# A change to a kernel

A Trainium2 kernel in raw Bass. Each change is traced through the code before it is run; then its result is given, and at the end why.

## The inputs

From the reference program:

~~~python
D_MODEL = 1024
BATCH = 1
SEQ = 1024
DEPTH = 1
SB_HEADS = 8
SB_HEAD_DIM = 64
SB_WIDTH = SB_HEADS * SB_HEAD_DIM
Q_BLOCK = 128
ML_HEADS = 4
ML_HEAD_DIM = 128
ML_WIDTH = ML_HEADS * ML_HEAD_DIM
ML_CHUNK = 64
CONV_WIDTH = 4
N_BRANCH = 2
SPLIT_SIZES = (SB_WIDTH, SB_WIDTH, SB_WIDTH, SB_WIDTH,
               ML_WIDTH, ML_WIDTH, ML_WIDTH, ML_WIDTH, ML_WIDTH,
               ML_HEADS, ML_HEADS, D_MODEL, D_MODEL)
IN_COLS = 4 * SB_WIDTH + 5 * ML_WIDTH + 2 * ML_HEADS + N_BRANCH * D_MODEL
F_GATE_OFFSET = 4 * SB_WIDTH + 5 * ML_WIDTH + ML_HEADS
DEEPNORM_ALPHA = (2.0 * DEPTH) ** 0.25
DEEPNORM_BETA = (8.0 * DEPTH) ** -0.25
LN_EPS = 1e-5
kernel_name = "hybrid_stickbreak_mlstm_deepnorm_adaln"
_drawn_inputs = setup_inputs
def setup_inputs(seed: int = 0) -> dict:
    key = jax.random.key(seed)
    ks = jax.random.split(key, 14)
    D = D_MODEL
    nrm = lambda k, shape: jax.random.normal(k, shape, jnp.float32)
    x = nrm(ks[0], (BATCH, SEQ, D))
    c = nrm(ks[1], (BATCH, D))
    w_ada = nrm(ks[2], (DEPTH, D, 3 * D)) * (0.1 * D ** -0.5)
    b_ada = 0.01 * nrm(ks[3], (DEPTH, 3 * D))
    w_in = nrm(ks[4], (DEPTH, D, IN_COLS)) * D ** -0.5
    b_in = 0.02 * nrm(ks[5], (DEPTH, IN_COLS))
    b_in = b_in.at[:, F_GATE_OFFSET:F_GATE_OFFSET + ML_HEADS].add(
        jnp.linspace(3.0, 6.0, ML_HEADS, dtype=jnp.float32))
    conv_w = nrm(ks[6], (DEPTH, CONV_WIDTH, 2 * ML_WIDTH)) * CONV_WIDTH ** -0.5
    conv_b = 0.02 * nrm(ks[7], (DEPTH, 2 * ML_WIDTH))
    ml_norm_g = 1.0 + 0.02 * nrm(ks[8], (DEPTH, ML_WIDTH))
    w_sb_proj = nrm(ks[9], (DEPTH, SB_WIDTH, D)) * (SB_WIDTH ** -0.5 * DEEPNORM_BETA)
    w_ml_proj = nrm(ks[10], (DEPTH, ML_WIDTH, D)) * (ML_WIDTH ** -0.5 * DEEPNORM_BETA)
    w_out = nrm(ks[11], (DEPTH, D, D)) * (D ** -0.5 * DEEPNORM_BETA)
    ln_g = 1.0 + 0.02 * nrm(ks[12], (DEPTH, D))
    ln_b = 0.02 * nrm(ks[13], (DEPTH, D))
    return {"x": x, "c": c, "w_ada": w_ada, "b_ada": b_ada, "w_in": w_in, "b_in": b_in,
            "conv_w": conv_w, "conv_b": conv_b, "ml_norm_g": ml_norm_g,
            "w_sb_proj": w_sb_proj, "w_ml_proj": w_ml_proj, "w_out": w_out,
            "ln_g": ln_g, "ln_b": ln_b}
def setup_inputs(seed=0):
    import zlib
    import numpy as np
    out = dict(_drawn_inputs(seed))
    spreads = {}
    factors = {'b_ada': 8.0, 'conv_b': 8.0, 'ml_norm_g': 8.0, 'ln_g': 2.89, 'ln_b': 2.747}
    for name, (base, spread) in spreads.items():
        noise = np.random.default_rng([zlib.crc32(name.encode()), seed]).standard_normal(out[name].shape)
        drawn = base * np.exp(spread * noise) if base else spread * noise
        out[name] = __import__('jax').numpy.asarray(drawn.astype(out[name].dtype))
    for name, factor in factors.items():
        out[name] = (out[name] * factor).astype(out[name].dtype)
    return out
~~~

## The kernel

This version passes the check below. Parts that the changes do not touch are left out, as marked.

~~~python
from contextlib import ExitStack
import concourse.bass as bass
from concourse import mybir
ALU = mybir.AluOpType
ACT = mybir.ActivationFunctionType
F32 = mybir.dt.float32
F32R = mybir.dt.float32r
P = 128
D = 1024
S = 1024
KT = D // P
HALF = 512
W_SB = 512
W_ML = 512
NH = W_ML // P
NC = S // P
SB_SCALE = 64 ** -0.5
ML_SCALE = 128 ** -0.5
ALPHA = 2.0 ** 0.25
# ... lines 20 to 25 stand in the diff
OFF_GSB = OFF_IF + 2 * NH
OFF_GML = OFF_GSB + D
ROW_B = 0
ROW_GSB = 36
ROW_GML = 44
ROW_CW = 52
ROW_CB = 84
ROW_NG = 92
ROW_ADA = 96
ROW_C = 120
JOB_MM = 3 * KT * 2
PRO_JOBS = 5
JOBS = ["mlk", "mlq", "mlv", "mlo", "mlz", "sbq", "sbk", "sbv", "sbz"]
JOBS_LAST = JOBS[:5] + ["gml0", "gsb0", "gsb1", "gsb2"]
NJ = len(JOBS)
GATE_0 = 3
J_GATES = PRO_JOBS + NH * NJ
J_MERGE = J_GATES + KT - GATE_0
J_OUT = J_MERGE + 3 * KT - 1
C_GATES, C_MERGE = 2 * J_GATES, 2 * J_MERGE
def merge_job(m, r):
    return m * 3 + (J_MERGE - 1 + r)
def merge_chunk(m, q):
    return m * 4 + (C_MERGE - 2 + q)
def merge_slot(u, q):
    return (u * 4 + (C_MERGE - 2 + q)) % 3
SLOTS = [(tb, part) for tb in range(NC) for part in range(1 if tb < 4 else 2)]
NS = len(SLOTS)
def keys(s):
    tb, part = SLOTS[s]
    if tb < 4:
        return 0, (tb + 1) * P
    return (0, HALF) if part else (HALF, (tb + 1) * P)
def n_keys(s):
    lo, hi = keys(s)
    return hi - lo
def diagonal(s):
    return SLOTS[s][1] == 0
def continues(s):
    return SLOTS[s][1] == 1
def closes(s):
    return s + 1 == NS or not continues(s + 1)
def caps(s):
# ... lines 69 to 97 left out
class Chain:
    def __init__(self, eng, semaphore):
        self.eng, self.semaphore, self.base, self.k, self.i, self.per = eng, semaphore, 0, 0, 0, 0
    def enter(self, i, per):
        self.i, self.per, self.k = i, per, 0
    def leave(self, rounds, where):
        assert self.k == self.per, (where, self.k, self.per)
        self.base, self.k, self.i, self.per = self.base + rounds * self.per, 0, 0, 0
    def mark(self, instruction):
        self.k += 1
        instruction.then_inc(self.semaphore, 1)
    def wait(self):
        self.eng.wait_ge(self.semaphore, self.i * self.per + (self.base + self.k))
    def __call__(self, instruction):
        self.mark(instruction)
        self.wait()
def build_kernel(nc, x, c, w_ada, b_ada, w_in, b_in, conv_w, conv_b, ml_norm_g, w_sb_proj, w_ml_proj, w_out,
                 ln_g, ln_b, out):
    ysb_dram = nc.dram_tensor("ysb_scratch", (NH, P, S), F32, kind="Internal").ap()
    bm_dram = nc.dram_tensor("bm_scratch", (NH, S), F32, kind="Internal").ap()
    yml_dram = nc.dram_tensor("yml_scratch", (NH, P, S), F32, kind="Internal").ap()
    w_in_v = w_in[0].rearrange("(k p) c -> p k c", p=P)
    w_ada_v = w_ada[0].rearrange("(k p) c -> p k c", p=P)
    w_sbp_v = w_sb_proj[0].rearrange("(k p) c -> p k c", p=P)
    w_mlp_v = w_ml_proj[0].rearrange("(k p) c -> p k c", p=P)
    w_out_v = w_out[0].rearrange("(k p) c -> p k c", p=P)
    x_v = x[0].rearrange("(t p) d -> p t d", p=P)
    out_v = out[0].rearrange("(t p) d -> p t d", p=P)
    with ExitStack() as ctx:
        def sb(name, shape, dt=F32, to=None):
            return (to or ctx).enter_context(nc.sbuf_tensor(name, shape, dt))
        def sem(name):
            return ctx.enter_context(nc.semaphore(name))
        bank = [ctx.enter_context(nc.psum_tensor(f"bank{n}", [P, HALF], F32)) for n in range(8)]
        proj_ps, z_ps, y_ps, misc_ps = bank[0:2], bank[2:4], bank[4], bank[5:8]
        hH = sb("hH", [P, KT, S], F32R)
        hL = sb("hL", [P, KT, S], F32R)
        w_raw = sb("w_raw", [P, 3, 4, P])
        wH = sb("wH", [P, 3, 4, P], F32R)
        wL = sb("wL", [P, 3, 4, P], F32R)
        cols = sb("cols", [P, P])
        ncols = sb("ncols", [P, P])
        silu_c = sb("silu_c", [P, KT])
        r_bias = sb("r_bias", [P, 1])
        ident = sb("ident", [P, P])
        ones = sb("ones", [P, P])
        stat_out = sb("stat_out", [P, 2, 2, 6])
        small = sb("small", [P, 48])
        loop = ExitStack()
        lt = lambda name, shape, dt=F32: sb(name, shape, dt, loop)
# ... lines 148 to 154 stand in the diff
        bm = lt("bm", [P, S])
        sig = lt("sig", [P, S])
        inner = ExitStack()
        it = lambda name, shape, dt=F32: sb(name, shape, dt, inner)
        qH, qL = it("qH", [P, S], F32R), it("qL", [P, S], F32R)
        kH, kL = it("kH", [P, S], F32R), it("kL", [P, S], F32R)
        v_tok = it("v_tok", [P, NC, P])
        g_cur = it("g_cur", [P, S])
        ez = [[it(f"ez{b}{h}", [P, HALF]) for h in range(2)] for b in range(2)]
        rem = [[it(f"rem{b}{h}", [P, HALF]) for h in range(2)] for b in range(2)]
        at_sb = [it(f"at{h}", [P, HALF]) for h in range(2)]
        y_stage = it("y_stage", [P, HALF])
        conv_in = it("conv_in", [P, 4 + S])
        m_q, m_k = it("m_q", [P, S]), it("m_k", [P, S])
        m_vraw = it("m_vraw", [P, S])
        m_gate = it("m_gate", [P, S])
        m_ktok = it("m_ktok", [P, NC, P])
        m_vtok = it("m_vtok", [P, NC, P + 1])
        m_num = it("m_num", [P, NC, P + 1])
        m_w = it("m_w", [P, NC, P])
        m_state = it("m_state", [P, P + 1])
        m_s = it("m_s", [P, P])
        m_tmp = it("m_tmp", [P, P + 1])
        h_tok = it("h_tok", [P, 4, NC])
        h_dec = it("h_dec", [P, NC])
        h_col = it("h_col", [P, 56])
        stat = it("stat", [P, NC, 6])
        mv = it("mv", [P, NC, 2])
        inner.close()
        pro = ExitStack()
        pt = lambda name, shape, dt=F32: sb(name, shape, dt, pro)
        x_rows = pt("x_rows", [P, NC, D])
        a_raw = pt("a_raw", [P, 4, D])
        a_acc = pt("a_acc", [P, 2, D])
        prm = pt("prm", [P, P])
        mod = pt("mod", [P, 2, KT])
        xT = pt("xT", [P, KT, S])
        pro.close()
        rows_ctx = ExitStack()
        rt = lambda name, shape, dt=F32: sb(name, shape, dt, rows_ctx)
        r_i, r_f, r_e = rt("r_i", [P, S]), rt("r_f", [P, S]), rt("r_e", [P, S])
        r_b, r_m, r_q = rt("r_b", [P, S]), rt("r_m", [P, S]), rt("r_q", [P, S])
# ... lines 197 to 200 left out
        after = ExitStack()
        at = lambda name, shape, dt=F32: sb(name, shape, dt, after)
        sigm = at("sigm", [P, S])
        yT = at("yT", [P, KT, S])
        m_prod = at("m_prod", [P, HALF])
        raw = at("raw", [P, 2, D])
        g_acc = at("g_acc", [P, D])
        merge = ExitStack()
        mt = lambda name, shape, dt=F32: sb(name, shape, dt, merge)
        ybH = [mt("ysbH", [P, NH, S], F32R), mt("ymlH", [P, NH, S], F32R)]
        ybL = [mt("ysbL", [P, NH, S], F32R), mt("ymlL", [P, NH, S], F32R)]
        stage = mt("stage", [P, 2, S])
        merge.close()
        yH = at("yH", [P, 2, KT, P], F32R)
        yL = at("yL", [P, 2, KT, P], F32R)
        x_in = at("x_in", [P, 2, D])
        res = at("res", [P, 2, D])
        gate1, lng, lnb = at("gate1", [P, D]), at("lng", [P, D]), at("lnb", [P, D])
        after.close()
        params_in, x_rows_in, bias_in = sem("params_in"), sem("x_rows_in"), sem("bias_in")
        a_in = [sem(f"ada_in{n}") for n in range(4)]
        w_in_s = [sem(f"weights_in{n}") for n in range(3)]
        consts = sem("consts_made")
        cols_done, c_exp, silu_done = sem("cols_done"), sem("c_exp"), sem("silu_done")
        ada_used, ada_done, mod_done = sem("ada_used"), sem("ada_done"), sem("mod_done")
        h_full, hH_done, hL_done = sem("h_full"), sem("hH_done"), sem("hL_done")
        rows_zero, rows_in, f_ln = sem("rows_zero"), sem("rows_in"), sem("f_ln")
        q_rows, q_exp, tok_done = sem("q_rows"), sem("q_exp"), sem("tok_done")
        wH_done, wL_done = sem("wH_done"), sem("wL_done")
        w_first_used = sem("w_first_used")
        filled = [sem(f"proj_filled{h}") for h in range(2)]
        drained = [sem(f"proj_drained{h}") for h in range(2)]
        m_filled = [sem(f"misc_filled{n}") for n in range(2)]
        m_drained = [sem(f"misc_drained{n}") for n in range(2)]
        bm_made, bm_out, bm_in = sem("bm_made"), sem("bm_out"), sem("bm_in")
        dec_filled, dec_drained = sem("dec_filled"), sem("dec_drained")
        sig_exp, sig_capped, sig_log, sig_done = sem("sig_exp"), sem("sig_capped"), sem("sig_log"), sem("sig_done")
        sig_used, g_made = sem("sig_used"), sem("g_made")
        o_capped, o_log, z_sum, m_gate_done = sem("o_capped"), sem("o_log"), sem("z_sum"), sem("m_gate_done")
        two = lambda name: [sem(f"{name}{h}") for h in range(2)]
        z_done, ex_done, ez_capped = two("z_done"), two("ex_done"), two("ez_capped")
        ln_done, rem_done = two("ln_done"), two("rem_done")
        scan_done, a_done = two("scan_done"), two("a_done")
        at_filled, at_out, pv_done = two("at_filled"), two("at_out"), two("pv_done")
        y_staged, y_stored = sem("y_staged"), sem("y_stored")
# ... lines 246 to 252 stand in the diff
        dve_step = sem("dve_step")
        y_in, yb_H, yb_L = [sem("y_in0"), sem("y_in1")], sem("yb_H"), sem("yb_L")
        raw_in, g_acc_step = [sem("gate_rows_in0"), sem("gate_rows_in1")], sem("g_acc_step")
        wo_in = [sem(f"w_out_in{n}") for n in range(7)]
        free = sem("loop_over")
        woH_done, woL_done = sem("woH_done"), sem("woL_done")
        g_capped, g_log, g_done = sem("gate_capped"), sem("gate_log"), sem("gate_sigmoid")
        yT_done, yH_done, yL_done, bc_in = sem("yT_done"), sem("yH_done"), sem("yL_done"), sem("broadcast_in")
        x_tile_in = [sem("x_tile_in0"), sem("x_tile_in1")]
        stored = [sem("stored0"), sem("stored1")]
        out_done, gate_done = sem("out_done"), sem("gate_done")
        nbias_done, normed = sem("mean_rstd_done"), sem("normed")
        block = ctx.enter_context(nc.Block())
        M_PRO, M_PER = [10, 9], [20, 20]
        F_V, F_MK, F_MV, F_CHUNK, F_HN = 0, 1, 2, 3, 19
        def m_count(n, i, k):
            return i * M_PER[n] + (M_PRO[n] + k)
        def job(i, j):
            return i * NJ + (PRO_JOBS + j)
        def chunk(i, c_):
            return i * 2 * NJ + (2 * PRO_JOBS + c_)
        def gate_buffer(n):
            return sigm if n == 0 or n > KT else yT[:, n - 1]
        wo_buffer = [raw[:, n // 2, (n % 2) * HALF:(n % 2 + 1) * HALF] for n in range(4)] + [
            w_raw[:, merge_slot(KT - 1, q)].rearrange("p k c -> p (k c)") for q in (1, 2, 3)]
        def conv_buffer(k):
            return (m_num[:, :, 0:P], sig[:].rearrange("p (c t) -> p c t", t=P))[k]
        def halves(h):
            return slice(h * HALF, (h + 1) * HALF)
        GROUP = {"sbq": 0, "sbk": 1, "sbv": 2, "sbz": 3, "mlq": 4, "mlk": 5, "mlv": 6, "mlo": 7, "mlz": 8}
        H_NEXT, H_TAP, H_CB, H_NG, H_NEG = 9, {"q": 18, "k": 22}, {"q": 26, "k": 27}, 28, 32
        def bias_of(name, negative=False):
            n = GROUP[name] + (H_NEXT if name[:2] == "sb" else 0) + (H_NEG if negative else 0)
            return h_col[:, n:n + 1]
        @block.sync
        def _(sp):
            bi = b_in[0]
            rows = [
                (ROW_C, c[0]), (ROW_ADA, b_ada[0]), (ROW_B, bi[0:OFF_IF]),
                (ROW_GSB, bi[OFF_GSB:OFF_GSB + 2 * D]), (ROW_CB, conv_b[0]), (ROW_NG, ml_norm_g[0]),
            ]
            for row, src in rows:
# ... lines 295 to 298 left out
            for t in range(NC):
# ... lines 300 to 336 left out
                start = [fixed(m * P + OFF_GML), fixed(m * P)]
                for q, (src, n) in enumerate([(w_in_v[:, 0:4], 0), (w_in_v[:, 4:8], 0), (w_sbp_v, 1), (w_mlp_v, 1)]):
                    if first and q < 2:
                        continue
                    split = None if q == 2 and not first else fixed(merge_chunk(m, q) + ((q == 1) - 2))
                    load(merge_slot(u, q), src[:, :, bass.ds(start[n], P)], split)
            merge_loads(0, 0, True)
            with sp.Fori(0, (KT - 2) // 3) as g:
                for u in range(3):
                    merge_loads(g * 3 + (u + 1), u + 1, False)
            merge_loads(KT - 1, KT - 1, False)
            for n in range(2 * KT):
                if n < 4:
                    sp.wait_ge(g_acc_step, KT)
                elif n < 7:
                    sp.wait_ge(wL_done, merge_chunk(KT - 1, n - 3) + 1)
                else:
                    sp.wait_ge(woL_done, n - 6)
                sp.dma_start(wo_buffer[n % 7], w_out_v[:, n // 2, halves(n % 2)]).then_inc(wo_in[n % 7], 16)
            sp.wait_ge(filled[1], J_OUT)
            sp.dma_start(gate1[:], b_ada[0:1, 2 * D:3 * D].broadcast_to((P, D))).then_inc(bc_in, 16)
            sp.dma_start(lng[:], ln_g[0:1, :].broadcast_to((P, D))).then_inc(bc_in, 16)
            sp.dma_start(lnb[:], ln_b[0:1, :].broadcast_to((P, D))).then_inc(bc_in, 16)
            for q in range(2):
                sp.dma_start(x_in[:, q:q + 1], x_v[:, q:q + 1]).then_inc(x_tile_in[q], 16)
            def pair(r, last):
                fixed = (lambda v: v) if last else sp.snap
                at_ = [fixed(r * 2 + q) for q in range(4)]
                done = [fixed(r * 2 + q + 1) for q in range(2)]
                for q in range(2):
                    sp.wait_ge(out_done, done[q])
                    sp.dma_start(out_v[:, bass.ds(at_[q], 1)], res[:, q:q + 1]).then_inc(stored[q], 16)
                    if not last:
                        sp.dma_start(x_in[:, q:q + 1], x_v[:, bass.ds(at_[2 + q], 1)]).then_inc(x_tile_in[q], 16)
            with sp.Fori(0, NC // 2 - 1) as r:
                pair(r, False)
            pair(NC // 2 - 1, True)
            for q in range(2):
                sp.wait_ge(stored[q], 16 * (NC // 2))
        @block.gpsimd
        def _(pool):
            g = nc.gpsimd
            g.memset(ident[:], 0.0).then_inc(consts, 1)
            g.memset(ones[:], 1.0).then_inc(consts, 1)
            g.memset(sel_all[:], 0.0).then_inc(consts, 1)
            pool.wait_ge(consts, 3)
            g.affine_select(out=ident[:], in_=ident[:], compare_op=ALU.not_equal, fill=1.0, base=0,
# ... lines 384 to 390 stand in the diff
            pool.wait_ge(consts, 7)
            g.affine_select(out=sel_all[:], in_=sel_all[:], compare_op=ALU.not_equal, fill=1.0, base=-32,
                            pattern=[[-1, NH], [0, P]], channel_multiplier=1).then_inc(consts, 1)
            pool.dma_start(r_bias[0:2 * NH, :], b_in[0, OFF_IF:OFF_GSB].rearrange("(p a) -> p a", a=1))\
                .then_inc(bias_in, 16)
            pool.wait_ge(m_filled[0], KT + 1)
            pool.wait_ge(m_filled[1], KT)
            for z in (r_i, r_f, r_if):
                g.memset(z[:], 0.0).then_inc(rows_zero, 1)
            g.memset(r_one[:], 1.0).then_inc(rows_zero, 1)
            pool.wait_ge(rows_zero, 4)
            g.memset(r_one[:, 0:S:P], 0.0).then_inc(rows_zero, 1)
            pool.wait_ge(drained[1], 1)
            for q in range(4):
                pool.dma_start(r_f[32 * q:32 * q + NH, :], r_if[NH:2 * NH, :]).then_inc(rows_in, 16)
                pool.dma_start(r_i[32 * q:32 * q + NH, :], r_if[0:NH, :]).then_inc(rows_in, 16)
            pool.wait_ge(bm_made, 1)
            pool.dma_start(bm_dram[:, :], bm[0:NH, :]).then_inc(bm_out, 16)
            def weights_of(i, s):
                w = n_keys(s)
                for h in range(2):
                    e, r = ez[s % 2][h][:, 0:w], rem[s % 2][h][:, 0:w]
                    pool.wait_ge(scan_done[h], i * NS + s + 1)
                    g.tensor_tensor(e, e, r, ALU.mult).then_inc(a_done[h], 1)
            with pool.Fori(0, NH - 1) as i:
                for s in range(NS):
                    weights_of(i, s)
            for s in range(NS):
                weights_of(NH - 1, s)
            pool.wait_ge(free, 1)
            pool.wait_ge(y_stored, 16 * (2 * NH + 1))
            pool.wait_ge(yml_stored, 16 * (NH + 1))
            def load_y(n):
                if n >= 2:
                    pool.wait_ge(yb_L, n - 1)
                pool.dma_start(stage[:, n % 2], (ysb_dram if n < NH else yml_dram)[n % NH]).then_inc(y_in[n % 2], 16)
            def load_gate_rows(k):
                if k >= 2:
                    pool.wait_ge(g_acc_step, k - 1)
                pool.dma_start(raw[:, k % 2], w_ada_v[:, k, 2 * D:3 * D]).then_inc(raw_in[k % 2], 16)
            for n in range(NH):
                load_y(2 * n)
                load_y(2 * n + 1)
                load_gate_rows(2 * n)
                load_gate_rows(2 * n + 1)
            with pool.Fori(1, NC // 2) as r:
                for q in range(2):
                    pool.wait_ge(yH_done, r * 2 + q + 1)
                    g.tensor_tensor(yL[:, q], yT[:, :, bass.ds(r * 2 * P + q * P, P)], yH[:, q], ALU.subtract)\
                        .then_inc(yL_done, 1)
        @block.tensor
        def _(pe):
            t = nc.tensor
            def split_product(ps, lhs, rhs, k, kt, done=None):
                (aH, aL), (bH, bL) = lhs, rhs
                t.matmul(ps, aH, bH, start=k == 0, stop=False)
                t.matmul(ps, aH, bL, start=False, stop=False)
                return t.matmul(ps, aL, bH, start=False, stop=k == kt - 1)
            def project(i, lo, hi, base_job=None):
                for n in range(lo, hi):
                    j, r = divmod(n, JOB_MM)
                    half, r = divmod(r, JOB_MM // 2)
                    k, term = divmod(r, 3)
                    number = job(i, j) if base_job is None else base_job + j
                    first = chunk(i, 2 * j) if base_job is None else 2 * (base_job + j)
                    slot0 = (2 * PRO_JOBS + 2 * j if base_job is None else first) % 3
                    if half == 0 and term == 0 and k % 4 == 0:
                        pe.wait_ge(wL_done, first + (k // 4 + 1))
                    if r == 0:
                        pe.wait_ge(drained[half], number)
                    slot = (slot0 + k // 4) % 3
                    w = (wL if term == 2 else wH)[:, slot, k % 4]
                    a = (hL if term == 1 else hH)[:, k, halves(half)]
                    ins = t.matmul(proj_ps[half][:], w, a, start=(r == 0), stop=(r == JOB_MM // 2 - 1))
                    if r == JOB_MM // 2 - 1:
                        ins.then_inc(filled[half], 1)
                    elif half == 1 and r == 11:
                        ins.then_inc(w_first_used, 1)
            pe.wait_ge(consts, 4)
            pe.wait_ge(params_in, 16 * 7)
            t.transpose(misc_ps[0][:, 0:P], prm[:], ident[:]).then_inc(m_filled[0], 1)
            for f in range(2 * KT):
                half, d = divmod(f, KT)
                n = f % 2
                if d == 0:
                    pe.wait_ge(x_rows_in, 16 * NC)
                if f // 2 + (1 - n) > 0:
                    pe.wait_ge(m_drained[n], f // 2 + (1 - n))
                for q in range(4):
                    ins = t.transpose(misc_ps[n][:, q * P:(q + 1) * P], x_rows[:, 4 * half + q, d * P:(d + 1) * P],
                                      ident[:])
                ins.then_inc(m_filled[n], 1)
            for d in range(KT):
                if d == 0:
                    pe.wait_ge(ada_used, 2 * KT)
                for what in range(2):
                    col = what * KT + d
                    ins = t.matmul(z_ps[d >= ADA_FIRST][:, col:col + 1], a_acc[:, what, d * P:(d + 1) * P],
                                   ones[:, 0:1], start=True, stop=True)
                if d + 1 in (ADA_FIRST, KT):
                    ins.then_inc(ada_done, 1)
            def gate_columns():
                pe.wait_ge(q_exp, 3)
                for n in range(2):
                    pe.wait_ge(m_drained[n], M_PRO[n] - 1)
                    for q in range(4):
                        cc = 4 * n + q
                        ins = t.transpose(misc_ps[n][:, q * P:(q + 1) * P], r_q[:, cc * P:(cc + 1) * P], ident[:])
                    ins.then_inc(m_filled[n], 1)
                for h in range(NH):
                    ins = t.matmul(misc_ps[2][:, h * NC:(h + 1) * NC], sel_all[32:64, h, :],
                                   r_q[32:64, P - 1:S:P], start=True, stop=True)
                ins.then_inc(dec_filled, 1)
            for k in range(KT):
                pe.wait_ge(hL_done, k + 1)
                for n in range(2):
                    if k % 4 == 0:
                        pe.wait_ge(wL_done, 2 * n + k // 4 + 1)
                    width = P if n else 2 * NH
                    slot = (2 * n + k // 4) % 3
                    for half in range(2):
                        ps = (proj_ps if n else misc_ps)[half][0:width, :]
                        ins = split_product(ps, (wH[:, slot, k % 4, 0:width], wL[:, slot, k % 4, 0:width]),
                                            (hH[:, k, halves(half)], hL[:, k, halves(half)]), k, KT)
# ... lines 515 to 607 left out
            def iteration(i, last):
# ... lines 609 to 630 left out
                for n in range(2):
                    pe.wait_ge(hn_done, i * NC + 4 * n + 4)
# ... lines 633 to 663 left out
            for n in range(2):
                pe.wait_ge(m_drained[n], m_count(n, NH, 0))
                t.matmul(misc_ps[n][:], ones[:], g_acc[:, halves(n)], start=True, stop=True)\
# ... lines 667 to 681 left out
            with pe.Fori(1, NC // 2) as r:
# ... lines 683 to 690 left out
        def _(act):
# ... lines 692 to 879 left out
            def load_forget_row(i):
# ... lines 881 to 883 left out
                act.dma_start(m_w[:].rearrange("p c t -> p (c t)"), row.broadcast_to((P, S))).then_inc(bm_in, 16)
# ... lines 885 to 888 left out
            def place2(i, s):
                if s == 0:
                    conv_exps(i, 0)
                if s == 1:
                    conv_sigmoid(i, 0)
                    act.wait_ge(w_sum, i + 1)
                    a.activation(m_w[:], m_w[:], ACT.Exp).then_inc(w_exp, 1)
                if s == 3:
                    token_major(i, F_MV, m_vtok)
            def iteration(i, last):
# ... lines 899 to 940 left out
                act.dma_start(dst, m_w[:].rearrange("p a b -> p (a b)")).then_inc(yml_stored, 16)
# ... lines 942 to 1021 left out
            with act.Fori(0, NC // 2 - 1) as r:
                out_pair(r, False)
            out_pair(NC // 2 - 1, True)
        @block.vector
        def _(dve):
# ... lines 1027 to 1036 left out
            link(v.tensor_scalar(small[:, 0:KT], small[:, 0:KT], 1.0, None, ALU.add))
# ... lines 1038 to 1040 left out
            def ada_rows(n):
# ... lines 1042 to 1046 left out
                else:
                    dve.wait_ge(ada_used, n - 1)
                    v.scalar_tensor_tensor(out=acc, in0=a_raw[:, n % 4], scalar=silu_c[:, k:k + 1], in1=acc,
                                           op0=ALU.mult, op1=ALU.add).then_inc(ada_used, 1)
# ... lines 1051 to 1070 left out
            def mod_columns(part, lo, hi):
                dve.wait_ge(ada_done, part + 1)
                z = z_ps[part]
                v.tensor_tensor(mod[:, 0, lo:hi], z[:, lo:hi], cols[:, ROW_ADA + lo:ROW_ADA + hi], ALU.add)\
                    .then_inc(mod_done, 1)
                v.scalar_tensor_tensor(out=mod[:, 1, lo:hi], in0=z[:, KT + lo:KT + hi], scalar=1.0,
                                       in1=cols[:, ROW_ADA + KT + lo:ROW_ADA + KT + hi], op0=ALU.add, op1=ALU.add)\
# ... lines 1078 to 1080 left out
            for d in range(KT):
# ... lines 1082 to 1087 left out
                v.tensor_scalar(xT[:, d], xT[:, d], mod[:, 1, d:d + 1], mod[:, 0, d:d + 1], ALU.mult, ALU.add)\
# ... lines 1089 to 1094 left out
            def row_logs():
# ... lines 1096 to 1098 left out
                v.tensor_tensor_scan(r_b[:], r_one[:], r_f[:], 0.0, ALU.mult, ALU.add).then_inc(dve_step, 1)
                link.k += 1
                link(v.tensor_tensor_scan(r_m[:], r_f[:], r_i[:], 0.0, ALU.add, ALU.max))
            def row_columns():
# ... lines 1103 to 1108 left out
                before = by(r_m[r, :])[:, 0:NC - 1, P - 1:P].to_broadcast((32, NC - 1, P))
                v.tensor_tensor(by(r_q[r, :])[:, 1:NC], by(bm[r, :])[:, 1:NC], before, ALU.add).then_inc(q_rows, 1)
# ... lines 1111 to 1113 left out
                ends = by(bm[r, :])[:, :, P - 1:P].to_broadcast((32, NC, P))
                v.tensor_tensor(by(r_q[r, :]), by(r_e[r, :]), ends, ALU.add).then_inc(q_rows, 1)
# ... lines 1116 to 1133 left out
            v.tensor_copy(dec[:].rearrange("p c h -> p h c"),
                          misc_ps[2][:, 0:NH * NC].rearrange("p (h c) -> p h c", h=NH))\
# ... lines 1136 to 1142 left out
            link.base, link.k = link.base + link.k, 0
# ... lines 1144 to 1190 left out
            def stick_left(i, s):
                w = n_keys(s)
                for h in range(2):
# ... lines 1194 to 1199 left out
                    v.tensor_tensor_scan(back, back, ones[:, 0:1].to_broadcast((P, w)), first, ALU.mult, ALU.min)\
# ... lines 1201 to 1206 left out
            def tasks(i, lo, hi, last):
                for what, n, half in events(lo, hi):
# ... lines 1209 to 1214 left out
                            dve.wait_ge(drained[h], job(i, 3) + 1)
                        v.tensor_scalar(m_gate[:], m_gate[:], EXP_CAP, None, ALU.min).then_inc(o_capped, 1)
                    elif what == "z_cap":
                        cap_sig(i * 2 + 1)
                    elif what == "z_sum":
                        dve.wait_ge(sig_log, i * 2 + 2)
                        dve.wait_ge(o_log, i + 1)
                        v.tensor_tensor(sig[:], sig[:], m_gate[:], ALU.add).then_inc(z_sum, 1)
                    elif what == "z_mul":
                        dve.wait_ge(drained[1], job(i, 4) + 1)
                        dve.wait_ge(sig_done, i * 2 + 2)
                        v.tensor_tensor(m_gate[:], sig[:], m_vraw[:], ALU.mult).then_inc(sig_used, 1)
                        dve.wait_ge(sig_used, i * 2 + 2)
                        dve.sem_inc(m_gate_done, 1)
            def cap_sig(use):
                dve.wait_ge(sig_exp, use * 2 + 2)
                v.tensor_scalar(sig[:], sig[:], EXP_CAP, None, ALU.min).then_inc(sig_capped, 1)
            def pair_gate(i):
                dve.wait_ge(sig_done, i * 2 + 1)
                v.tensor_tensor(g_cur[:], next_g[:], sig[:], ALU.mult).then_inc(sig_used, 1)
                dve.wait_ge(sig_used, i * 2 + 1)
            def conv_sum(i, k):
                which, half = ("k", "q")[k // 2], k % 2
                dst = (m_k, m_q)[k // 2][:, halves(half)]
                tap = lambda j: h_col[:, H_TAP[which] + j:H_TAP[which] + j + 1]
                src = lambda j: conv_in[:, half * HALF + j:half * HALF + j + HALF]
                dve.wait_ge(drained[half], job(i, k // 2) + 1)
                link(v.tensor_scalar(dst, src(3), tap(3), h_col[:, H_CB[which]:H_CB[which] + 1], ALU.mult, ALU.add))
                for j in (2, 1):
                    link(v.scalar_tensor_tensor(out=dst, in0=src(j), scalar=tap(j), in1=dst, op0=ALU.mult,
                                                op1=ALU.add))
                v.scalar_tensor_tensor(out=dst, in0=src(0), scalar=tap(0), in1=dst, op0=ALU.mult, op1=ALU.add)\
                    .then_inc(conv_acc, 1)
            def conv_bound(i, k):
                dve.wait_ge(conv_exp, i * 2 + k + 1)
                v.tensor_scalar(conv_buffer(k), conv_buffer(k), EXP_CAP, None, ALU.min).then_inc(conv_cap, 1)
            def conv_silu(i, k):
                dst = (m_k, m_q)[k][:].rearrange("p (c t) -> p c t", t=P)
                dve.wait_ge(conv_sig, i * 2 + k + 1)
                v.scalar_tensor_tensor(out=dst, in0=conv_buffer(k), scalar=ML_SCALE if k else 1.0, in1=dst,
                                       op0=ALU.mult, op1=ALU.mult).then_inc(conv_done, 1)
            def chunk_weights(i):
# ... lines 1257 to 1267 stand in the diff
                    w = h_tok[:, 3, 4 * n:4 * n + 4].unsqueeze(2).to_broadcast((P, 4, P))
                    v.tensor_tensor(m_ktok[:, 4 * n:4 * n + 4], misc_ps[n][:].rearrange("p (a b) -> p a b", a=4), w,
                                    ALU.mult).then_inc(m_drained[n], 1)
# ... lines 1271 to 1277 stand in the diff
                                       in1=misc_ps[1][:, 0:P + 1], op0=ALU.mult, op1=ALU.add)\
                    .then_inc(m_drained[1], 1)
            def aggregate(cc):
                link.mark(v.bn_aggr(mv[:, cc], stat[:, cc]))
            def chunk_values(i, cc):
                dve.wait_ge(m_filled[0], m_count(0, i, F_CHUNK + 2 * cc) + 2)
                v.tensor_scalar(m_tmp[:], misc_ps[1][:, 2 * P:3 * P + 1], h_tok[:, 1, cc:cc + 1], None, ALU.mult)\
                    .then_inc(m_drained[1], 1)
                dve.wait_ge(m_drained[1], m_count(1, i, F_CHUNK + 2 * cc) + 2)
                v.tensor_tensor(m_num[:, cc], misc_ps[0][:, 2 * P:3 * P + 1], m_tmp[:], ALU.add)\
                    .then_inc(m_drained[0], 1)
                if cc:
                    aggregate(cc - 1)
                dve.wait_ge(m_drained[0], m_count(0, i, F_CHUNK + 2 * cc) + 2)
                link.mark(v.bn_stats(stat[:, cc], m_num[:, cc, 0:P]))
            def newton(y, var, tmp):
                link(v.tensor_tensor(tmp, y, y, ALU.mult))
                link(v.scalar_tensor_tensor(out=tmp, in0=var, scalar=EPS, in1=tmp, op0=ALU.add, op1=ALU.mult))
                link(v.tensor_scalar(tmp, tmp, -0.5, 1.5, ALU.mult, ALU.add))
                link(v.tensor_tensor(y, y, tmp, ALU.mult))
            def norm_head(i):
                den, rden, var, y, tmp, rr = [small[:, 8 * n:8 * n + 8] for n in range(6)]
                link(v.tensor_copy(den, m_num[:, :, P]))
                link.mark(v.scalar_tensor_tensor(out=rden, in0=den, scalar=-1.0, in1=den, op0=ALU.mult, op1=ALU.max))
                aggregate(NC - 1)
                link.wait()
                link(v.tensor_tensor(den, rden, h_tok[:, 2, :], ALU.max))
                link(v.reciprocal(rden, den))
                link(v.tensor_tensor(tmp, rden, rden, ALU.mult))
                v.tensor_tensor(var, mv[:, :, 1], tmp, ALU.mult).then_inc(var_done, 1)
                dve.wait_ge(rstd_exp, i + 1)
                newton(y, var, tmp)
                link(v.tensor_tensor(rr, y, rden, ALU.mult))
                for cc in range(NC):
                    v.tensor_scalar(m_num[:, cc, 0:P], m_num[:, cc, 0:P], mv[:, cc, 0:1], rr[:, cc:cc + 1],
                                    ALU.subtract, ALU.mult).then_inc(hn_done, 1)
            def gate_head(i):
                for n in range(2):
                    dve.wait_ge(m_gate_done, i + 1)
                    dve.wait_ge(m_filled[n], m_count(n, i, F_HN) + 1)
                    v.scalar_tensor_tensor(out=m_w[:, 4 * n:4 * n + 4].rearrange("p a b -> p (a b)"),
                                           in0=misc_ps[n][:], scalar=h_col[:, H_NG:H_NG + 1],
                                           in1=m_gate[:, halves(n)], op0=ALU.mult, op1=ALU.mult)\
                        .then_inc(m_drained[n], 1)
                for n in range(2):
                    dve.wait_ge(m_drained[n], m_count(n, i, F_HN) + 1)
            def place0(i, s):
                if s >= 4:
                    chunk_scores(i, s - 4)
            def place1(i, s):
                if s == 0:
                    conv_sum(i, 1)
                if s == 1:
                    conv_bound(i, 0)
            def place2(i, s):
                if s == 0:
                    pair_gate(i)
                if s == 1:
                    chunk_weights(i)
                    conv_sum(i, 2)
                if s == 2:
                    conv_sum(i, 3)
                    weighted_keys(i)
            def iteration(i, last):
                segs, end = segments()
                split_pair(i)
                cap_sig(i * 2)
                head_columns(i, last)
                tasks(i, -1, 24, last)
                conv_sum(i, 0)
                tasks(i, 24, PRE, last)
                for s in range(NS):
                    p0, p1, p2, p3 = segs[s]
                    place0(i, s)
                    cap_odds(i, s)
                    if s == 2:
                        conv_silu(i, 0)
                    if s == 3:
                        conv_bound(i, 1)
                    if s == 5:
# ... lines 1358 to 1365 stand in the diff
                        chunk_values(i, s - 4)
                    tasks(i, p1, p2, last)
                    place1(i, s)
                    place2(i, s)
                    tasks(i, p2, p3, last)
                norm_head(i)
                tasks(i, segs[-1][3], end, last)
                gate_y(i, 1)
                if last:
                    for g in range(C_GATES + 2, C_GATES + 5):
                        split_low(g % 3, g + 1)
                gate_head(i)
            per = 48
            with dve.Fori(0, NH - 1) as i:
                link.enter(i, per)
                iteration(i, False)
            link.leave(NH - 1, "iteration")
            link.enter(0, 0)
            iteration(NH - 1, True)
            link.base, link.k = link.base + link.k, 0
            dve.sem_inc(free, 1)
            def cap_gate(n, job_number):
                z = gate_buffer(n) if isinstance(n, int) else sigm
                for half in range(2):
                    dve.wait_ge(drained[half], job_number + 1)
                v.tensor_scalar(z[:], z[:], EXP_CAP, None, ALU.min).then_inc(g_capped, 1)
            def gate_sum(k):
                dve.wait_ge(raw_in[k % 2], 16 * (k // 2 + 1))
                if k == 0:
                    v.tensor_scalar(g_acc[:], raw[:, 0], silu_c[:, 0:1], None, ALU.mult).then_inc(g_acc_step, 1)
                else:
                    v.scalar_tensor_tensor(out=g_acc[:], in0=raw[:, k % 2], scalar=silu_c[:, k:k + 1], in1=g_acc[:],
                                           op0=ALU.mult, op1=ALU.add).then_inc(g_acc_step, 1)
                dve.wait_ge(g_acc_step, k + 1)
            def branch_low(n):
                dve.wait_ge(yb_H, n + 1)
                v.tensor_tensor(ybL[n // NH][:, n % NH], stage[:, n % 2], ybH[n // NH][:, n % NH], ALU.subtract)\
                    .then_inc(yb_L, 1)
            def freed_low(m):
                for half in range(2):
                    g = 2 * (J_GATES + m - GATE_0) + 3 + half
                    split_low(g % 3, g + 1)
            for n, m in enumerate(range(GATE_0 + 1, KT - 1)):
# ... lines 1409 to 1418 left out
            def merge_tile(m, u, first, last):
# ... lines 1420 to 1438 left out
                for half in range(2):
# ... lines 1440 to 1445 left out
                    v.tensor_tensor(row(half), row(half), m_prod[:], ALU.add).then_inc(yT_done, 1)
# ... lines 1447 to 1468 left out
            for n in range(2):
                dve.wait_ge(m_filled[n], m_count(n, NH, 0) + 1)
                h = halves(n)
                v.scalar_tensor_tensor(out=gate1[:, h], in0=misc_ps[n][:], scalar=1.0, in1=gate1[:, h],
                                       op0=ALU.add, op1=ALU.add).then_inc(gate_done, 1)
            dve.wait_ge(gate_done, 2)
            def finish_tile(r, q):
# ... lines 1476 to 1478 left out
                v.tensor_tensor(row, row, lnb[:], ALU.add).then_inc(out_done, 1)
            def norm_tile(r, q, first, last):
# ... lines 1481 to 1483 left out
                for part in ((0,), (1,)) if q and last else ((0, 1),):
# ... lines 1485 to 1493 left out
                    link(v.scalar_tensor_tensor(out=row[:, h], in0=x_in[:, q, h], scalar=ALPHA, in1=row[:, h],
                                                op0=ALU.mult, op1=ALU.add))
# ... lines 1496 to 1514 left out
            link.base, link.k = link.base + link.k, 0
            with dve.Fori(1, NC // 2 - 1) as r:
                link.enter(r - 1, 16)
                out_pair(r, False, False)
            link.leave(NC // 2 - 2, "output")
            out_pair(NC // 2 - 1, False, True)
            finish_tile(NC // 2 - 1, 1)
# ... lines 1522 to 1537 left out
~~~

## The check

Each version is built for the chip and then run in the instruction-level simulator with its race detector on. The run must end, and the outputs must be finite and agree with the reference within bounds. A version can fail by a data race, a semaphore race, a deadlock, NaN or inf, wrong values, a read of memory that it has not written, or a refusal by the build. The simulator fills memory that was never written with NaN and refuses most reads of bytes that still belong to an earlier tile. The race detector takes semaphore waits and drains, with what follows from them, as order. Queue order serves between TensorE's matmuls and transposes, except in the row-tile case below; on another engine it does not order a compute instruction's write after an earlier compute instruction's read, whatever the distance. It also counts as data races, when nothing orders them, two engines on one PSUM bank and 32-partition quadrant, reads included; two matmuls from different row tiles of one tiling mode into one bank and quadrant; and two Pool instructions in which different Q7 cores both read or both write the same 16 partitions, the cores being counted from each operand's start partition. A wait on an engine's compute instruction covers its earlier compute instructions. Most reads of SBUF or PSUM bytes last written under another tensor's name are refused, padding included.

## Change 1, to the kernel above

~~~diff
--- before.py
+++ after.py
@@ -20,6 +20,7 @@
 EPS = 1e-5
 SOFT_CAP = 30.0
 EXP_CAP = 2.0 ** 62
+BARRED = -1.0e4
 OFF_SB = [0, W_SB, 2 * W_SB, 3 * W_SB]
 OFF_ML = [4 * W_SB + n * W_ML for n in range(5)]
 OFF_IF = 4 * W_SB + 5 * W_ML
@@ -148,7 +149,7 @@
         next_q, next_k = lt("next_q", [P, S]), lt("next_k", [P, S])
         next_v, next_g = lt("next_v", [P, S]), lt("next_g", [P, S])
         earlier = lt("earlier", [P, P])
-        notbefore = lt("notbefore", [P, P])
+        barred = lt("barred", [P, P])
         sel_all = lt("sel_all", [P, NH, P])
         tok = lt("tok", [P, NC, 4, NH])
         dec = lt("dec", [P, NC, NH])
@@ -246,7 +247,7 @@
         pair_split, h_cols = sem("pair_split"), sem("h_cols_done")
         conv_acc, conv_done, conv_pad = sem("conv_acc"), sem("conv_done"), sem("conv_pad")
         conv_exp, conv_cap, conv_log, conv_sig = sem("conv_exp"), sem("conv_cap"), sem("conv_log"), sem("conv_sig")
-        w_sum, w_exp, w_mask = sem("w_sum"), sem("w_exp"), sem("w_mask")
+        w_sum, w_exp = sem("w_sum"), sem("w_exp")
         state_zero = sem("state_zero")
         var_done, rstd_ln, rstd_exp = sem("var_done"), sem("rstd_ln"), sem("rstd_exp")
         hn_done, yml_stored = sem("hn_done"), sem("yml_stored")
@@ -384,7 +385,7 @@
                             pattern=[[-1, P]], channel_multiplier=1).then_inc(consts, 1)
             g.affine_select(out=earlier[:], in_=ones[:], compare_op=ALU.is_gt, fill=0.0, base=0,
                             pattern=[[-1, P]], channel_multiplier=1).then_inc(consts, 1)
-            g.affine_select(out=notbefore[:], in_=ones[:], compare_op=ALU.is_ge, fill=0.0, base=0,
+            g.affine_select(out=barred[:], in_=sel_all[:, 0, :], compare_op=ALU.is_ge, fill=BARRED, base=0,
                             pattern=[[1, P]], channel_multiplier=-1).then_inc(consts, 1)
             g.affine_select(out=sel_all[:], in_=sel_all[:], compare_op=ALU.not_equal, fill=1.0, base=0,
                             pattern=[[-1, NH], [0, P]], channel_multiplier=1).then_inc(consts, 1)
@@ -1257,11 +1258,9 @@
                 dve.wait_ge(bm_in, i * 16 + 16)
                 u = h_tok[:, 0, :].unsqueeze(2).to_broadcast((P, NC, P))
                 link(v.tensor_tensor(m_w[:], m_w[:], u, ALU.add))
-                v.tensor_scalar(m_w[:], m_w[:], 0.0, None, ALU.min).then_inc(w_sum, 1)
-            def mask_chunk_weights(i):
-                dve.wait_ge(w_exp, i + 1)
-                v.tensor_tensor(m_w[:], m_w[:], notbefore[:].unsqueeze(1).to_broadcast((P, NC, P)), ALU.mult)\
-                    .then_inc(w_mask, 1)
+                v.scalar_tensor_tensor(out=m_w[:], in0=m_w[:], scalar=0.0,
+                                       in1=barred[:].unsqueeze(1).to_broadcast((P, NC, P)),
+                                       op0=ALU.min, op1=ALU.add).then_inc(w_sum, 1)
             def weighted_keys(i):
                 for n in range(2):
                     dve.wait_ge(m_filled[n], m_count(n, i, F_MK) + 1)
@@ -1271,7 +1270,7 @@
             def chunk_scores(i, cc):
                 dve.wait_ge(m_filled[0], m_count(0, i, F_CHUNK + 2 * cc) + 1)
                 if cc == 0:
-                    dve.wait_ge(w_mask, i + 1)
+                    dve.wait_ge(w_exp, i + 1)
                 v.tensor_tensor(m_s[:], misc_ps[0][:, 0:P], m_w[:, cc], ALU.mult).then_inc(m_drained[0], 1)
                 dve.wait_ge(m_filled[1], m_count(1, i, F_CHUNK + 2 * cc) + 2)
                 v.scalar_tensor_tensor(out=m_state[:], in0=m_state[:], scalar=h_dec[:, cc:cc + 1],
@@ -1358,8 +1357,6 @@
                         gate_y(i, 0)
                     tasks(i, p0, p1, last)
                     stick_left(i, s)
-                    if s == 2:
-                        mask_chunk_weights(i)
                     if s == 3:
                         conv_silu(i, 1)
                     if s >= 4:
~~~

### Trace

1. The hunks in diff order.
- A constant `BARRED = -1.0e4` is added.
- The loop tile `notbefore` [P, P] becomes `barred`, with the same shape and place.
- The semaphore `w_mask` is dropped.
- The Pool `affine_select` that built `notbefore` from `ones` now builds `barred` from `sel_all[:, 0, :]` with fill `BARRED`.
- `chunk_weights` ends in one `scalar_tensor_tensor` (min with 0, then add `barred`), and `mask_chunk_weights` is removed.
- `chunk_scores` waits `w_exp` at `i + 1` instead of `w_mask`.
- The call of `mask_chunk_weights` at s == 2 in the Vector iteration is removed.

2. Values of the mask. The pattern is `[[1, P]]` with `channel_multiplier=-1` and base 0, so the tested value at partition p, column t is t - p. Where it is >= 0 the element is `in_`, elsewhere it is the fill. Before, `in_` was 1.0 and the fill 0.0, giving a multiplier. Now `in_` should be 0.0 and the fill -1e4, giving an addend. For p = 5, t = 4 the sum is min(w, 0) - 1e4, whose exponential underflows to 0. For t = 5 it is min(w, 0), unchanged. The product with a 0/1 mask after the exponential equals the exponential of the barred sum. The arithmetic agrees, provided that `sel_all[:, 0, :]` is still zero when it is read.

3. Is `sel_all` zero and written at that time? `g.memset(sel_all[:], 0.0).then_inc(consts, 1)` is the third increment, and `pool.wait_ge(consts, 3)` stands before the selects. With three memsets the value 3 needs all of them, so the zeros have landed under the name `sel_all`. The read side after the memset is ordered.

4. What follows that read on the same engine? Printed in full, the Pool queue after the wait is: select on `ident` in place, select into `earlier` from `ones`, select into `barred` from `sel_all[:, 0, :]`, then `g.affine_select(out=sel_all[:], in_=sel_all[:], compare_op=ALU.not_equal, fill=1.0, base=0, ...)`. Only after this comes `pool.wait_ge(consts, 7)`. The counts fit: 3 memsets and 4 selects make 7.

5. Does anything order the last select's write of `sel_all` after the read for `barred`? The read covers columns 0 to 127 of head 0 on 128 partitions, and the write covers all NH = 4 blocks of 128 columns, head 0 included, so the bytes overlap: 128 fp32 values in each partition, 512 bytes. Between the two instructions there is no wait, no drain and no other line. The wait on 7 comes after the writer, so it cannot hold it back. The wait on 3 is met before either starts.

6. Could queue order close it? The check states that queue order serves between TensorE's matmuls and transposes, and that on another engine it does not order a compute instruction's write after an earlier compute instruction's read. The Trainium skill's GPSIMD page says also that consecutive Pool instructions are no barrier between the Q7 cores, each going on when its own share is done. Here core k reads and writes its own 16 partitions in both, so stale values on silicon are not shown by that page, but the stated detector does not count queue order. The write after the read stands unordered.

7. Did the earlier code have such a pair? There `earlier` and `notbefore` both read `ones`, which no printed Pool line writes again in this stretch, and `sel_all` was read only by its own in-place selects, the second behind the wait on 7. So the new input creates the pair. The two neighbours `earlier` and `ident` touch other tiles, and `barred` itself has one writer.

8. Does the value 4 wait of the PE, `pe.wait_ge(consts, 4)`, change? The number and order of increments on `consts` is the same as before, 3 + 4 + the final one. Nothing new there.

9. The Vector side: `chunk_weights` at s == 1 waits `bm_in`, adds u to `m_w` through `link`, which waits for its own completion, and then runs the fused operation in place. Its first read of `barred` is far behind the prologue: the Pool queue passes `consts` 7 before the row memsets and the `rows_in` loads on which `bm_made`, `bm_out` and the row columns depend. Whether the printed waits form that whole chain to the Vector engine depends partly on left-out lines. `scalar_tensor_tensor` with fp32 SBUF inputs, a scalar immediate and a zero-step broadcast in `in1` is the form that the removed `tensor_tensor` used for its operand; both start at partition 0, so quadrants agree.

10. Removal of the mask step: the ACT line waits `w_sum` at i + 1, exponentiates `m_w` and increments `w_exp`. The Vector line `dve.wait_ge(w_exp, i + 1)` at cc == 0 (s == 4) then precedes the first read of `m_w`. For i = 0 the value is 1, for i = 3 it is 4; one increment for each head. Later chunks follow on the same engine behind that wait. The rewrite of `m_w` in `gate_head` comes after the `m_drained` waits that cover the reads. No cycle appears: `w_exp` depends on `w_sum`, which depends on `chunk_weights` at s == 1, earlier in the Vector queue. The `link` count `per = 48` is untouched, since neither the old `tensor_scalar` nor the removed multiply used `link`.

11. Weighing. The arithmetic, the semaphore counts and the operands hold, and the tile sizes do not change. The one open pair is the Pool read of `sel_all[:, 0, :]` for `barred` against the immediately following in-place write of `sel_all`, with no wait between them. It lies at the start of the kernel and exists on every schedule, so a data race is the forecast first failure, ahead of anything in the head loop.

Verdict before the run: it fails with a data race (chance of passing: 4 in 100).

### Result

The version failed with a data race.

~~~text
RaceCondition: Single-core race (core 0)
WRITE(sel_all) without proper synchronization with prior op READ(sel_all) which is Pool instruction #11, but this WRITE is only synchronized with Pool instructions through #7.
Prior Instruction I-523 :  PL TensorScalarAffineSelect out=[dt.float32@barred_set:[[128, 128], [1, 128]]] in=[R[Pool_val_-971227136_524], dt.float32@sel_all_set:[[512, 128], [1, 128]]] base=0 pattern=[[1, 128]] channel_multiplier=-1 compare_op=AluOpType.is_ge fill_value=nan  update:S[consts_made]++1
Current Instruction I-526 :  PL TensorScalarAffineSelect out=[dt.float32@sel_all_set:[[512, 128], [1, 512]]] in=[R[Pool_val_1065353216_527], dt.float32@sel_all_set:[[512, 128], [1, 512]]] base=0 pattern=[[-1, 4], [0, 128]] channel_multiplier=1 compare_op=AluOpType.not_equal fill_value=nan  update:S[consts_made]++1
~~~

## Trying a fix

Step 5 found it: Pool #11 reads `sel_all[:, 0, :]` for `barred`, and the next select writes `sel_all` while synchronized only through #7. A repair must make that write wait on `consts` at 6, which is 3 memsets plus 3 selects; the wait on 7 comes too late.

~~~diff
--- before.py
+++ after.py
@@ -388,4 +388,5 @@
             g.affine_select(out=barred[:], in_=sel_all[:, 0, :], compare_op=ALU.is_ge, fill=BARRED, base=0,
                             pattern=[[1, P]], channel_multiplier=-1).then_inc(consts, 1)
+            pool.wait_ge(consts, 6)
             g.affine_select(out=sel_all[:], in_=sel_all[:], compare_op=ALU.not_equal, fill=1.0, base=0,
                             pattern=[[-1, NH], [0, P]], channel_multiplier=1).then_inc(consts, 1)
~~~

Six increments stand before the new wait and the seventh behind it, so 6 is reachable only once the read for `barred` has finished, and it cannot deadlock. The counts for the PE wait on 4 and the Pool wait on 7 stay as they were. The remaining risk is a fault that this early stop hid in the head loop, where the mask step and its earlier wait on `w_exp` are gone and some lines are left out. The printed waits there hold, so a pass is likely. Chance of passing: 90 in 100.

The patched version passed the check.

The run confirms that `pool.wait_ge(consts, 6)` clears the race and that 6 deadlocks nothing; it was not run on a chip. The patch cures the fault by order and keeps the whole change. It gives up the overlap of the last of these four selects with the three before it, `ident` and `earlier` included. "A repair must make that write wait on `consts` at 6" is too strong: the check also takes drains as order.

## Why change 1 failed

The rule is the check's own: off TensorE, queue order does not order a compute instruction's write after an earlier compute instruction's read. Before the change, the select for `notbefore` read `ones`, which no printed Pool line rewrites after its memset, so no such write followed its read.

On a chip likely only the checker objects. Both operands start at partition 0, and the Trainium skill's GPSIMD page says a core starts the next instruction when its share of the last is finished, so each core should have read its partitions before overwriting them. Not run.

The trace in hindsight. The forecast was right, by the right cause. Steps 5 and 6 decided it, and the failing run confirms the unordered pair that they name.

Step 7 is false in "`sel_all` was read only by its own in-place selects": the PE also reads `sel_all[32:64, h, :]` in `gate_columns`. The finding does not rest on it.

Step 9 rested partly on left-out lines for the order between building `barred` and its first Vector read. The patched version's pass settles that for the simulator, together with the claim of step 10 that `w_exp` can replace `w_mask`; the failing run reached neither.

To carry over. When the input of a compute instruction on an engine other than TensorE is redirected to a buffer that a later compute instruction of the same engine writes, look for a semaphore wait or a drain that orders that write after that read; under this check queue order on such an engine does not supply it.
